# A change to a kernel

A Trainium2 kernel in raw Bass. Each change is traced through the code before it is run; then its result is given, and at the end why.

## The inputs

From the reference program:

~~~python
D_MODEL = 1024
BATCH = 1
SEQ = 1024
DEPTH = 1
D_MIX = D_MODEL
HEAD_DIM = 64
NSA_HEADS = 8
NSA_KV_HEADS = 2
NSA_GROUP = NSA_HEADS // NSA_KV_HEADS
D_NSA = NSA_HEADS * HEAD_DIM
D_KV = NSA_KV_HEADS * HEAD_DIM
D_CONV = D_MIX - D_NSA
CONV_GROUPS = D_CONV // HEAD_DIM
CONV_WIDTH = 3
N_BRANCH = 3
ROPE_THETA = 500000.0
ROT_DIM = HEAD_DIM // 4
CMP_LEN = 32
CMP_STRIDE = 16
CMP_HIDDEN = 2 * HEAD_DIM
SEL_BLOCK = 64
SEL_TOPK = 16
WINDOW = 512
Q_BLOCK = 64
EPS = 1e-6
NEG_INF = -1e30
FORCE_SCORE = 1e9
SPLIT_SIZES = (D_NSA, 6 * D_KV, N_BRANCH * NSA_HEADS, D_NSA, D_CONV, D_CONV, D_CONV, D_CONV)
D_IN = sum(SPLIT_SIZES)
SPLIT_POINTS = tuple(int(v) for v in np.cumsum(SPLIT_SIZES)[:-1])
kernel_name = "hybrid_nsa_shortconv_layer"
_drawn_inputs = setup_inputs
def setup_inputs(seed: int = 0) -> dict:
    key = jax.random.key(seed)
    ks = jax.random.split(key, 17)
    L = DEPTH
    def nrm(k, shape, scale):
        return jax.random.normal(k, shape, jnp.float32) * scale
    f_in = CMP_LEN * HEAD_DIM
    return {
        "x": nrm(ks[0], (BATCH, SEQ, D_MODEL), 1.0),
        "norm_w": 1.0 + nrm(ks[1], (L, D_MODEL), 0.01),
        "w_in": nrm(ks[2], (L, D_MODEL, D_IN), D_MODEL ** -0.5),
        "q_norm_w": 1.0 + nrm(ks[3], (L, HEAD_DIM), 0.01),
        "k_norm_w": 1.0 + nrm(ks[4], (L, N_BRANCH, HEAD_DIM), 0.01),
        "cmp_k_pos": nrm(ks[5], (L, CMP_LEN, HEAD_DIM), 0.02),
        "cmp_k_w1": nrm(ks[6], (L, f_in, CMP_HIDDEN), f_in ** -0.5),
        "cmp_k_b1": nrm(ks[7], (L, CMP_HIDDEN), 0.01),
        "cmp_k_w2": nrm(ks[8], (L, CMP_HIDDEN, HEAD_DIM), CMP_HIDDEN ** -0.5),
        "cmp_v_pos": nrm(ks[9], (L, CMP_LEN, HEAD_DIM), 0.02),
        "cmp_v_w1": nrm(ks[10], (L, f_in, CMP_HIDDEN), f_in ** -0.5),
        "cmp_v_b1": nrm(ks[11], (L, CMP_HIDDEN), 0.01),
        "cmp_v_w2": nrm(ks[12], (L, CMP_HIDDEN, HEAD_DIM), CMP_HIDDEN ** -0.5),
        "conv_w": nrm(ks[13], (L, CONV_WIDTH, D_CONV), CONV_WIDTH ** -0.5),
        "conv_b": nrm(ks[14], (L, D_CONV), 0.01),
        "w_out": nrm(ks[15], (L, D_MIX, D_MODEL), D_MIX ** -0.5),
    }
def setup_inputs(seed=0):
    import zlib
    import numpy as np
    out = dict(_drawn_inputs(seed))
    spreads = {}
    factors = {'norm_w': 6.551,
     'q_norm_w': 64.0,
     'k_norm_w': 64.0,
     'cmp_k_pos': 64.0,
     'cmp_k_b1': 64.0,
     'cmp_v_pos': 64.0,
     'cmp_v_b1': 200.0,
     'conv_b': 200.0,
     'cmp_k_w1': 7.113,
     'cmp_k_w2': 7.083,
     'cmp_v_w1': 6.85,
     'cmp_v_w2': 5.699}
    for name, (base, spread) in spreads.items():
        noise = np.random.default_rng([zlib.crc32(name.encode()), seed]).standard_normal(out[name].shape)
        drawn = base * np.exp(spread * noise) if base else spread * noise
        out[name] = __import__('jax').numpy.asarray(drawn.astype(out[name].dtype))
    for name, factor in factors.items():
        out[name] = (out[name] * factor).astype(out[name].dtype)
    return out
~~~

## The kernel

This version passes the check below. Parts that the changes do not touch are left out, as marked.

~~~python
from contextlib import ExitStack
import numpy as np
import concourse.bass as bass
from concourse import mybir
F32 = mybir.dt.float32
F32R = mybir.dt.float32r
BF16 = mybir.dt.bfloat16
U16 = mybir.dt.uint16
ALU = mybir.AluOpType
ACT = mybir.ActivationFunctionType
AX = mybir.AxisListType
P = 128
# ... lines 13 to 16 left out
HD = 64
# ... lines 18 to 148 left out
    for hf in range(2):
        assert step_of(16 * TILES.index(("cb", t, 2328 + P * t)) + 8 * hf + 7) >= c + 2 + 2 * hf
WOUT_STEP = step_of(OUT_0 - 9) + 1
LAST_STEPS = (output_step(2 * LAST) + 6, output_step(2 * LAST + 1))
def wout_at(k):
    return [j for j in range(2 * NK) if WOUT_STEP + j // 2 == k]
def wout_piece(j):
    n, k = divmod(j, NK)
    return KT_ORDER[k], slice(n * 512, (n + 1) * 512)
def transposes_until():
    tp, pt, at, pv = 1, 0, {}, {}
    for k in range(STEPS):
        n, t = turns_at(k)
        if n is not None:
            tp += len(t)
            pt += len(t)
            at[n], pv[n] = tp, pt
        if queries_at(k) is not None:
            tp += 1
    return at, pv
def hybrid_layer(nc: bass.Bass, x, xcm, wpack, wside, wout, normw, qnorm, knorm, par, const, maskc, out):
    with ExitStack() as ctx:
        def sb(name, shape, dt=F32, c=ctx):
            return c.enter_context(nc.sbuf_tensor(name, shape, dt))
        cst = sb("cst", [P, NC_])
        maskb = sb("maskb", [P, NB_], BF16)
        gate = sb("gate", [P, NT, 3 * HEADS])
        kend = sb("kend", [P, GROUPS, P + CB], F32R)
        vcmp = sb("vcmp", [P, GROUPS, P], F32R)
        nmax = sb("nmax", [P, 4, 2])
        psums = sb("psums", [P, 4, 2])
        precip = sb("precip", [P, 4, 2])
        prm = sb("prm", [P, NPAR])
        zeros = sb("zeros", [P, 512], BF16)
        nw = sb("nw", [P, NK])
        with ExitStack() as c:
            xlow = sb("xlow", [P, 4, SEQ], F32, c)
        kst = sb("kst", [P, 2, GROUPS, SEQ], F32R)
        val = sb("val", [P, 2, NT, GROUPS, P], F32R)
        mixn = sb("mixn", [P, 4, SEQ])
        with ExitStack() as c:
            xc = sb("xc", [P, 2, 16, P], F32R, c)
        mixc = sb("mixc", [P, 4, SEQ])
        qp = sb("qp", [P, 16 * 512])
        with ExitStack() as c:
            hh = sb("hh", [P, NK, SEQ], F32R, c)
            hl = sb("hl", [P, NK, SEQ], F32R, c)
        with ExitStack() as c:
            woh = sb("woh", [P, NK, DM], F32R, c)
            wol = sb("wol", [P, NK, DM], F32R, c)
            with ExitStack() as d:
                wh, wl = [None, None], [None, None]
                for s in (1, 0):
                    wh[s] = sb(f"wh{s}", [P, NK * (256 + 24 * s)], F32R, d)
                    wl[s] = sb(f"wl{s}", [P, NK * (256 + 24 * s)], F32R, d)
                sq = sb("sq", [P, 2, 512], F32, d)
                hnorm = sb("hnorm", [P, 4, HD], F32, d)
                w2h = sb("w2h", [P, 2, HD], F32R, d)
                w2l = sb("w2l", [P, 2, HD], F32R, d)
                stat = sb("stat", [P, 5, NSTAT], F32, d)
                qtmp = sb("qtmp", [P, 4 * 256], F32, d)
                hid = sb("hid", [P, 4, P], F32, d)
                ckr = sb("ckr", [P, 2, HD], F32, d)
                cksq = sb("cksq", [P, HD], F32, d)
                cktmp = sb("cktmp", [P, 4, ROT], F32, d)
                hbias = sb("hbias", [P, 2], F32, d)
            with ExitStack() as d:
                fh, fl = [None] * 3, [None] * 3
                for s in range(3):
                    fh[s] = sb(f"fh{s}", [P, 512], F32R, d)
                    fl[s] = sb(f"fl{s}", [P, 512], F32R, d)
                fraw = [sb(f"fraw{s}", [P, 512], F32, d) for s in range(2)]
            with ExitStack() as d:
                xo = [sb(f"xo{s}", [P, 512], F32, d) for s in range(2)]
                msh = sb("msh", [P, NK, P], F32R, d)
                msl = sb("msl", [P, NK, P], F32R, d)
                wor = [None, None] + [sb(f"wor{s}", [P, 512], F32, d) for s in (2, 3)]
                qd = sb("qd", [P, GH, 2, HD], F32, d)
                qh = sb("qh", [P, GH, P], F32R, d)
                ql = sb("ql", [P, GH, P], F32R, d)
# ... lines 229 to 234 stand in the diff
                with ExitStack() as f:
                    wor[0], wor[1] = (sb(f"wor{s}", [P, 512], F32, f) for s in (0, 1))
        with ExitStack() as c:
            pj = [c.enter_context(nc.psum_tensor(f"pj{s}", [P, 512], F32)) for s in range(4)]
            xt = [c.enter_context(nc.psum_tensor(f"xt{s}", [P, 512], F32)) for s in range(4)]
        with ExitStack() as c:
            sc = [c.enter_context(nc.psum_tensor(f"sc{s}", [P, 1024], F32)) for s in range(2)]
            tp = [c.enter_context(nc.psum_tensor(f"tp{s}", [P, 512], F32)) for s in range(2)]
            po = c.enter_context(nc.psum_tensor("po", [P, 512], F32))
            pf = c.enter_context(nc.psum_tensor("pf", [P, 512], F32))
        def sem(name):
            return ctx.enter_context(nc.semaphore(name))
        const_in, param_in, normw_in = sem("const_in"), sem("param_in"), sem("normw_in")
        x_in = [sem(f"x_in{s}") for s in range(NK + 3)]
        raw_in = [sem(f"raw_in{s}") for s in range(4)]
        scratch_set, zeros_set = sem("scratch_set"), sem("zeros_set")
        masks_in, w2_hi, w2_ready = sem("masks_in"), sem("w2_hi"), sem("w2_ready")
        x_sq, sq_added, sums_turned = sem("x_sq"), sem("sq_added"), sem("sums_turned")
        x_sum, x_std, r_ready = sem("x_sum"), sem("x_std"), sem("r_ready")
        rb_ready, rb_turned = sem("rb_ready"), sem("rb_turned")
        hh_ready, hl_ready, q_low = sem("hh_ready"), sem("hl_ready"), sem("q_low")
        xs_ready, hs_ready, ls_ready = sem("xs_ready"), sem("hs_ready"), sem("ls_ready")
        q_sums = sem("q_sums")
        wh_ready, wl_ready = sem("wh_ready"), sem("wl_ready")
        item_done, act_rel, dve_rel = sem("item_done"), sem("act_rel"), sem("dve_rel")
        sq_ready, sq_read = sem("sq_ready"), sem("sq_read")
        head_std = sem("head_std")
        th_ready, q_normed = sem("th_ready"), sem("q_normed")
        blocks_ready, xch_ready, xcl_ready = sem("blocks_ready"), sem("xch_ready"), sem("xcl_ready")
        hid_done, hid_pre, hid_tanh, hid_act = sem("hid_done"), sem("hid_pre"), sem("hid_tanh"), sem("hid_act")
        hdh_ready, hdl_ready, cmp_done = sem("hdh_ready"), sem("hdl_ready"), sem("cmp_done")
        ck_raw, ck_std, cv_hi, cv_ready = sem("ck_raw"), sem("ck_std"), sem("cv_hi"), sem("cv_ready")
        ck_sum = sem("ck_sum")
        keys_normed, kt_done, kt_hi, kt_ready = sem("keys_normed"), sem("kt_done"), sem("kt_hi"), sem("kt_ready")
        gate_raw, gate_tanh = sem("gate_raw"), sem("gate_tanh")
        dve_chain, pool_chain = sem("dve_chain"), sem("pool_chain")
        fraw_in = [sem(f"fraw_in{s}") for s in range(2)]
        fh_ready, fl_ready, half_used = sem("fh_ready"), sem("fl_ready"), sem("half_used")
        f_done, f_tanh, cz_done = sem("f_done"), sem("f_tanh"), sem("cz_done")
        f_free = [sem(f"f_free{s}") for s in range(2)]
        conv_first, conv_done = sem("conv_first"), sem("conv_done")
        wor_in = [sem(f"wor_in{s}") for s in range(4)]
        woh_ready, wol_ready = sem("woh_ready"), sem("wol_ready")
        qd_ready, qh_ready, kend_ready = sem("qd_ready"), sem("qh_ready"), sem("kend_ready")
        s_done, max_ready, exp_done = sem("s_done"), sem("max_ready"), sem("exp_done")
        recip_ready, factor_ready = sem("recip_ready"), sem("factor_ready")
        p_act, p_dve, cmp_scaled = sem("p_act"), sem("p_dve"), sem("cmp_scaled")
        tp_done, tp_read, pth_ready = sem("tp_done"), sem("tp_read"), sem("pth_ready")
        pv_done, ot_copied, o_read, mix_ready = sem("pv_done"), sem("ot_copied"), sem("o_read"), sem("mix_ready")
        msh_ready, msl_ready = sem("msh_ready"), sem("msl_ready")
        last_hi, last_lo = sem("last_hi"), sem("last_lo")
        out_done, out_ready, mixc_used = sem("out_done"), sem("out_ready"), sem("mixc_used")
        xo_in = [sem(f"xo_in{s}") for s in range(2)]
        stored = [sem(f"stored{s}") for s in range(2)]
        ident = cst[:, C_ID:C_ID + P]
        causal = lambda n: maskb[:, B_SEL + SEQ - n * P:B_SEL + SEQ]
        banded = maskb[:, B_WIN:B_CMP]
        blocked = maskb[:, B_CMP:NB_].rearrange("p (t c) -> p t c", t=NT)
        xch, xcl = xc[:, 0], xc[:, 1]
        hdh, hdl = kend[:, 0, 0:P], kend[:, 1, 0:P]
        tiles = lambda ap, t: ap[:, t * P:(t + 1) * P]
        raw = [qp[:, 512 * s:512 * (s + 1)] for s in range(4)]
        stage = qp[:, 4 * 512:8 * 512]
        qn = qp[:, 8 * 512:16 * 512].rearrange("p (t c) -> p t c", t=NT)
        krows = [mixn[:, 2:4, :].rearrange("p a s -> p (a s)"), stage]
        krows = [v.rearrange("p (t g u d) -> p t g u d", t=NT, g=GROUPS, u=2) for v in krows]
        blocks = [mixn[:, 2 * f:2 * f + 2, :] for f in range(2)]
        xsq = [mixn[:, 0, :], mixn[:, 1, :], mixn[:, 2, :]]
        sums = mixn[:, 0, :]
        rb = mixn[:, 1, :].rearrange("p (t c) -> p t c", t=NT)
        xk = lambda k: xlow[:, k, :] if k < 4 else mixc[:, k - 4, :]
        qbank = lambda t: pj[t] if t < 4 else xt[t - 4]
        cmp_bank = [xt[3][:, 0:HD], xt[2][:, 256:256 + HD]]
        tp_end, pv_end = transposes_until()
        first_item = [sum(items_of(a) for a in range(e)) for e in range(NE + 1)]
        releases, ra, rd = [], 0, 0
        kind_of = [kind for kind, *_ in ENTRIES for _ in range(ITEMS.get(kind, 4))]
        for kind, *_ in ENTRIES:
            for _ in range(ITEMS.get(kind, 4)):
                ra += kind in ("q", "kv", "kc")
                rd += kind in ("kv", "kc", "z")
# ... lines 316 to 493 left out
        def _(act):
            A = nc.scalar.activation
            def weights(p):
# ... lines 497 to 503 left out
                nc.scalar.copy(wh[s][:, c:c + w], raw[p % 4][:, 0:w]).then_inc(wh_ready, 1)
# ... lines 505 to 515 left out
            def scaled_hi(hf, ks):
                cols = slice(hf * 512, (hf + 1) * 512)
                act.wait_ge(item_done, first_item[E_KV1] + 4 * (hf + 1))
                for k in ks:
                    act.wait_ge(xs_ready, 8 * hf + k + 1)
                    nc.scalar.copy(hh[:, k, cols], xk(k)[:, cols]).then_inc(hs_ready, 1)
            def item(e, m):
# ... lines 523 to 526 left out
                if kind in ("q", "kv"):
# ... lines 528 to 530 left out
                    if kind == "q":
                        A(sq[:, tk % 2, :], bank[:, :], ACT.Square).then_inc(sq_ready, 1)
                        nc.scalar.copy(qn[:, m, :], bank[:, :]).then_inc(act_rel, 1)
# ... lines 534 to 541 left out
                elif kind == "kc":
                    f, hf = divmod(m, 2)
                    o, s = (0, 16) if hf == 0 else (496, 0)
                    nc.scalar.copy(blocks[f][0:HD, 0, hf * 512:(hf + 1) * 512], bank[0:HD, :])
                    nc.scalar.copy(blocks[f][HD:P, 0, o:o + 512 - s], bank[0:HD, s:512]).then_inc(act_rel, 1)
# ... lines 547 to 552 left out
            def key_hi(n, dst):
                act.wait_ge(kt_done, n + 1)
                nc.scalar.copy(dst, xt[n % 2][:, :]).then_inc(kt_hi, 1)
# ... lines 556 to 562 left out
            def block_hi(f):
# ... lines 564 to 568 left out
                for g in range(GROUPS):
                    nc.scalar.copy(o[:, :, g], v[:, :, g]).then_inc(xch_ready, 1)
            def half_hi(h):
                act.wait_ge(fraw_in[h % 2], 16 * (h // 2 + 1))
                half_free(act, h)
                nc.scalar.copy(fh[h % 3][:, :], fraw[h % 2][:, :]).then_inc(fh_ready, 1)
# ... lines 575 to 592 left out
            nc.scalar.copy(w2h[:, :, :], prm[:, P_W2:P_W2 + 128].rearrange("p (f d) -> p f d", f=2)).then_inc(w2_hi, 1)
# ... lines 594 to 613 left out
            def queries(u):
# ... lines 615 to 618 left out
                nc.scalar.copy(qh[:, :, :], tp[tpn % 2][:, :].rearrange("p (h q) -> p h q", h=GH)).then_inc(qh_ready, 1)
# ... lines 620 to 646 left out
            block_hi(1)
            act.wait_ge(cmp_done, 1)
            A(cksq[:, :], cmp_bank[0], ACT.Square).then_inc(ck_raw, 1)
            nc.scalar.copy(ckr[:, 0, :], cmp_bank[0]).then_inc(ck_raw, 1)
            act.wait_ge(ck_sum, 1)
            root(S_CK, 1, HD, ck_std)
            keys_hi(0, 4, 1)
            item(E_Z, 1)
            keys_hi(2, 4, 1)
            item(E_Z, 2)
            hidden(1)
            act.wait_ge(kt_done, 9)
            nc.scalar.copy(kend[:, :, P:P + CB], xt[0][:, 0:P].rearrange("p (g c) -> p g c", g=GROUPS)).then_inc(kt_hi, 1)
            for h in range(2):
                half_hi(h)
            item(E_Z, 3)
            act.wait_ge(cmp_done, 2)
            for g in range(GROUPS):
                for r in (0, CB):
                    ins = nc.scalar.copy(vcmp[r:r + CB, g, 0:HD], cmp_bank[1][g * HD:(g + 1) * HD, :])
            ins.then_inc(cv_hi, 1)
            act.wait_ge(gate_raw, NT)
            A(gate[:, :, :], gate[:, :, :], ACT.Tanh, scale=0.5).then_inc(gate_tanh, 1)
            half_hi(2)
            def side(f):
                kind, t, _ = TILES[f // 2]
                cols = slice(f % 2 * 512, (f % 2 + 1) * 512)
                if kind in ("z", "cz"):
                    act.wait_ge(f_done, f + 1)
                    if kind == "cz" and 2 * t + f % 2:
                        act.wait_ge(cz_done, 2 * t + f % 2)
                    if kind == "z" and f >= 1:
                        bank_free(act, f - 1)
                    A(th[:, :], side_bank(f), ACT.Tanh, scale=0.5).then_inc(f_tanh, 1)
                elif kind == "ch":
                    act.wait_ge(f_done, f + 1)
                    nc.scalar.copy(mixc[:, t, cols], side_bank(f)).then_inc(f_free[bank_of(f)], 1)
                elif kind == "cc" and f % 2 == 1:
                    bank_free(act, f - 1)
                    bank_free(act, f)
                    A(mixc[:, t, :], ub[:, 2:2 + SEQ], ACT.Identity, scale=prm[:, P_CW + 3 * t + 2:P_CW + 3 * t + 3],
                      bias=prm[:, P_CB + t:P_CB + t + 1]).then_inc(conv_first, 1)
            def exponentials(s):
                w, h = divmod(s, 4)
                i, g = UNITS[w // 2]
                act.wait_ge(max_ready, s + 1)
                if h == 0 and w >= 2:
                    act.wait_ge(tp_done, tp_end[w - 2])
                if w % 2 == 0:
                    o = sel_column(i)
                    A(sel_probs(i, h), sc[s % 2][:, o:o + (i + 1) * P], ACT.Exp, scale=-1.0,
                      bias=nmax[:, s % 4, 0:1], accum_out=psums[:, s % 4, 0:1]).then_inc(exp_done, 1)
                else:
                    e = end_column(i)
                    A(cmp_probs(i, h), sc[s % 2][:, e + P:e + P + CB], ACT.Exp, scale=-1.0,
                      bias=nmax[:, s % 4, 1:2], accum_out=psums[:, s % 4, 1:2])
                    A(win_probs(i, h), sc[s % 2][:, win_column(i):e + P], ACT.Exp, scale=-1.0,
                      bias=nmax[:, s % 4, 0:1], accum_out=psums[:, s % 4, 0:1]).then_inc(exp_done, 1)
            def prob_hi(kind):
                nonlocal tpn, ptn
                act.wait_ge(tp_done, tpn + 1)
                if ptn >= 2:
                    act.wait_ge(pv_done, ptn - 1)
                if kind == "c":
                    nc.scalar.copy(pth[ptn % 2][0:CB, :], tp[tpn % 2][0:CB, :])
                    nc.scalar.copy(pth[ptn % 2][CB:P, :], tp[tpn % 2][0:CB, :]).then_inc(pth_ready, 1)
                else:
                    nc.scalar.copy(pth[ptn % 2][:, :], tp[tpn % 2][:, :]).then_inc(pth_ready, 1)
                tpn += 1
                ptn += 1
            queries(0)
            side(0)
            for k in range(STEPS):
                _, turned = turns_at(k)
                if 1 <= k <= NS:
                    exponentials(k - 1)
                for kind, _ in turned[:1]:
                    prob_hi(kind)
                u = output_at(k)
                if u is not None:
# ... lines 727 to 735 stand in the diff
                for kind, _ in turned[1:]:
                    prob_hi(kind)
                s = k - 2
                if 0 <= s < NS and s % 4 in ACT_HEADS:
                    act.wait_ge(factor_ready, len(ACT_HEADS) * (s // 4) + ACT_HEADS.index(s % 4) + 1)
                    A(main_probs(s), main_probs(s), ACT.Copy, scale=precip[:, s % 4, 0:1]).then_inc(p_act, 1)
                for f in side_ends(k, 1):
                    if f < NF:
                        side(f)
                for h in halves_at(k):
                    half_hi(h)
                for j in wout_at(k):
                    kt, cols = wout_piece(j)
                    act.wait_ge(wor_in[j % 4], 16 * (j // 4 + 1))
                    act.wait_ge(f_done, NF - 1 if j < NK else NF)
                    nc.scalar.copy(woh[:, kt, cols], wor[j % 4][:, :]).then_inc(woh_ready, 1)
                m = mixn_half_at(k)
                if m is not None:
                    act.wait_ge(mix_ready, 2 * m + 2)
                    if m >= 1:
                        act.wait_ge(out_done, 2 * m)
                    nc.scalar.copy(msh[:, 0:4, :], mixn[:, :, m * P:(m + 1) * P]).then_inc(msh_ready, 1)
                if k in LAST_STEPS:
                    g = LAST_STEPS.index(k)
                    act.wait_ge(mix_ready, 2 * LAST + g + 1)
                    if g == 0:
                        act.wait_ge(out_done, 2 * LAST)
                    nc.scalar.copy(msh[:, 2 * g:2 * g + 2, :], mixn[:, 2 * g:2 * g + 2, LAST * P:]).then_inc(last_hi, 1)
                m = mixc_half_at(k)
                if m is not None:
                    if m == 0:
                        act.wait_ge(f_done, NF)
                        act.wait_ge(cz_done, 8)
                    else:
                        act.wait_ge(mixc_used, m)
                    nc.scalar.copy(msh[:, 4:8, :], mixc[:, :, m * P:(m + 1) * P]).then_inc(msh_ready, 1)
                if queries_at(k) is not None:
                    queries(queries_at(k))
        @block.vector
        def _(dve):
            V = nc.vector
            chain = 0
            def link(ins):
                nonlocal chain
                chain += 1
                ins.then_inc(dve_chain, 1)
                dve.wait_ge(dve_chain, chain)
            def inv_std(lo, n, width, ready, count):
                s = lambda r: stat[:, r, lo:lo + n]
                dve.wait_ge(ready, count)
                V.tensor_scalar(s(3), s(0), 1.0 / width, EPS, ALU.mult, ALU.add)
                link(V.reciprocal(s(2), s(1)))
                link(V.tensor_tensor(s(4), s(2), s(2), ALU.mult))
                link(V.scalar_tensor_tensor(s(4), s(4), -0.5, s(3), ALU.mult, ALU.mult))
                link(V.scalar_tensor_tensor(s(2), s(4), 1.5, s(2), ALU.add, ALU.mult))
            def rope(v, cos, sin, tmp):
                a, b = v[..., 0:ROT], v[..., ROT:2 * ROT]
                V.tensor_tensor(tmp[0], a, cos, ALU.mult)
                V.tensor_tensor(tmp[1], b, sin, ALU.mult)
                V.tensor_tensor(tmp[2], b, cos, ALU.mult)
                link(V.tensor_tensor(tmp[3], a, sin, ALU.mult))
                V.tensor_tensor(a, tmp[0], tmp[1], ALU.subtract)
                return V.tensor_tensor(b, tmp[2], tmp[3], ALU.add)
            def item(e, m):
                kind, _, _, idx = ENTRIES[e]
                n = first_item[e] + m
                bank = pj[n % 4]
                if kind == "q":
                    dve.wait_ge(sq_ready, m + 1)
                    V.tensor_reduce(stat[:, 0, 8 * m:8 * m + 8], sq[:, m % 2, :].rearrange("p (h d) -> p h d", h=8),
                                    AX.X, ALU.add).then_inc(sq_read, 1)
                    return
                if kind == "kv":
                    tk = NT + NT * idx + m
                    lo = S_KV + 16 * idx + 2 * m
                    dve.wait_ge(sq_ready, tk + 1)
                    V.tensor_reduce(stat[:, 0, lo:lo + 2], sq[:, tk % 2, 0:128].rearrange("p (h d) -> p h d", h=2),
                                    AX.X, ALU.add).then_inc(sq_read, 1)
                    dve.wait_ge(act_rel, releases[n][0])
                    raw_v = bank[:, 128:256].rearrange("p (g d) -> p g d", g=GROUPS)
# ... lines 816 to 829 left out
                elif kind == "z":
                    dve.wait_ge(th_ready, m + 1)
                    V.scalar_tensor_tensor(mixn[:, 2 * idx + f, cols], sq[:, 0, :], 1.0, bank[:, :], ALU.add, ALU.mult)\
# ... lines 833 to 842 left out
            def channel_add(k):
# ... lines 844 to 846 left out
                V.tensor_tensor(sums, sums, xsq[1 + k % 2], ALU.add).then_inc(sq_added, 1)
# ... lines 848 to 879 left out
            for hf in range(2):
                ins = V.tensor_reduce(stat[:, 0, S_X + 4 * hf:S_X + 4 * hf + 4],
                                      xt[hf][:, :].rearrange("p (t c) -> p t c", t=4), AX.X, ALU.add)
# ... lines 883 to 955 left out
            def hidden(f):
                dve.wait_ge(hid_done, f + 1)
                link(V.tensor_copy(hid[:, 1], xt[2][:, 0:P]))
                link(V.tensor_tensor(hid[:, 0], xt[2][:, P:2 * P], hid[:, 1], ALU.add))
                link(V.tensor_tensor(hbias[:, f:f + 1], hid[:, 0, CB - 1:CB], prm[:, P_B1 + f:P_B1 + f + 1], ALU.add))
                V.tensor_scalar(hid[:, 0], hid[:, 0], hbias[:, f:f + 1], None, ALU.add).then_inc(hid_pre, 1)
                dve.wait_ge(hid_tanh, f + 1)
                V.scalar_tensor_tensor(hid[:, 2], hid[:, 1], 1.0, hid[:, 0], ALU.add, ALU.mult).then_inc(hid_act, 1)
# ... lines 964 to 990 left out
            V.tensor_reduce(stat[:, 0, S_CK:S_CK + 1], cksq[:, :], AX.X, ALU.add).then_inc(ck_sum, 1)
# ... lines 992 to 1013 left out
            link(V.tensor_scalar(gate[:, :, :], gate[:, :, :], 0.5, 0.5, ALU.mult, ALU.add))
            g0 = gate[:, 0, :].rearrange("p (h b) -> p h b", b=3)[:, :, 0]
            link(V.tensor_scalar(g0, g0, cst[:, C_VALID:C_VALID + 1], None, ALU.mult))
            def side(f):
# ... lines 1018 to 1020 left out
                if kind == "z":
                    dve.wait_ge(f_tanh, f + 1)
                    V.scalar_tensor_tensor(mixn[:, t, cols], th[:, :], 1.0, side_bank(f), ALU.add, ALU.mult)\
# ... lines 1024 to 1030 left out
                            dve.wait_ge(conv_done, t)
                    V.tensor_tensor(ub[:, 2 + f % 2 * 512:2 + (f % 2 + 1) * 512], side_bank(f), mc, ALU.mult)\
                        .then_inc(f_free[bank_of(f)], 1)
                elif kind == "cb":
                    dve.wait_ge(f_done, f + 1)
                    if f % 2:
                        dve.wait_ge(conv_done, t + 1)
                    V.tensor_tensor(mc, side_bank(f), mc, ALU.mult).then_inc(f_free[bank_of(f)], 1)
                elif kind == "cz":
                    dve.wait_ge(f_tanh, 4 + 2 * t + f % 2 + 1)
                    V.scalar_tensor_tensor(th[:, :], th[:, :], 1.0, side_bank(f), ALU.add, ALU.mult)\
                        .then_inc(f_free[bank_of(f)], 1)
                    bank_free(dve, f)
                    V.scalar_tensor_tensor(mc, th[:, :], 0.5, mc, ALU.mult, ALU.mult).then_inc(cz_done, 1)
            def convolve(t, j):
                lo, tap = j // 2 * 512, 1 - j % 2
                y = mixc[:, t, lo:lo + 512]
                cw = prm[:, P_CW + 3 * t + tap:P_CW + 3 * t + tap + 1]
                if j == 0:
                    dve.wait_ge(conv_first, t + 1)
                ins = V.scalar_tensor_tensor(y, ub[:, tap + lo:tap + lo + 512], cw, y, ALU.mult, ALU.add)
                if j < 3:
                    link(ins)
                else:
                    ins.then_inc(conv_done, 1)
            def scale(s):
                w, h = divmod(s, 4)
                i, g = UNITS[w // 2]
                b = w % 2
                main = gate_of(s, 2 if b else 1)
                factor = precip[:, s % 4, 0:1]
                if b and w >= 3:
                    dve.wait_ge(cmp_scaled, 4 * (w // 2))
                dve.wait_ge(exp_done, s + 1)
                V.reciprocal(precip[:, s % 4, 0:1 + b], psums[:, s % 4, 0:1 + b]).then_inc(recip_ready, 1)
                dve.wait_ge(recip_ready, s + 1)
                if h in ACT_HEADS:
                    V.tensor_tensor(factor, factor, main, ALU.mult).then_inc(factor_ready, 1)
                else:
                    p = main_probs(s)
                    V.tensor_scalar(p, p, factor, main, ALU.mult, ALU.mult).then_inc(p_dve, 1)
            def masked_maxima(row, mask, most):
                return V.tensor_tensor_reduce(row, row, mask, -1.0, -NEG, ALU.add, ALU.min, most)
            def maxima(s):
                w, _ = divmod(s, 4)
                i, g = UNITS[w // 2]
                dve.wait_ge(s_done, s + 1)
                if w % 2 == 0:
                    o = sel_column(i)
                    masked_maxima(sc[s % 2][:, o:o + (i + 1) * P], causal(i + 1), nmax[:, s % 4, 0:1]).then_inc(max_ready, 1)
                else:
                    e = end_column(i)
                    masked_maxima(sc[s % 2][:, e + P:e + P + CB], blocked[:, i, :], nmax[:, s % 4, 1:2])
                    masked_maxima(sc[s % 2][:, win_column(i):e + P], banded if i >= WT else causal(i + 1),
                                  nmax[:, s % 4, 0:1]).then_inc(max_ready, 1)
            def prob_lo(kind):
                nonlocal tpn, ptn
                dve.wait_ge(pth_ready, ptn + 1)
                if kind == "c":
                    low = pth[ptn % 2][CB:P, :]
                    V.tensor_tensor(low, tp[tpn % 2][0:CB, :], low.bitcast(F32), ALU.subtract).then_inc(tp_read, 1)
                else:
                    V.tensor_tensor(ptl[ptn % 2][:, :], tp[tpn % 2][:, :], pth[ptn % 2][:, :].bitcast(F32),
                                    ALU.subtract).then_inc(tp_read, 1)
                tpn += 1
                ptn += 1
            def residual(c):
                dve.wait_ge(out_done, c + 1)
                dve.wait_ge(xo_in[c % 2], 16 * (c // 2 + 1))
                V.tensor_tensor(xo[c % 2][:, :], side_bank(NF + c), xo[c % 2][:, :], ALU.add).then_inc(out_ready, 1)
            queries(0)
            side(0)
            dve.wait_ge(masks_in, 16)
            for k in range(STEPS):
                if k < NS:
                    maxima(k)
                _, turned = turns_at(k)
                for kind, _ in turned[:1]:
                    prob_lo(kind)
                u = output_at(k)
# ... lines 1111 to 1118 stand in the diff
                    convolve(t, j)
                for f in side_ends(k, 0):
                    if f < NF:
                        side(f)
                for c in out_ends(k, 0):
                    residual(c)
                if u is not None:
                    i, g = UNITS[u]
                    dve.wait_ge(o_read, u + 1)
                    mx = mixn[:, 2 * g:2 * g + 2, i * P:(i + 1) * P]
                    V.scalar_tensor_tensor(mx, mx, 0.5, ot[:, :, :], ALU.mult, ALU.mult).then_inc(mix_ready, 1)
                for kind, _ in turned[1:]:
                    prob_lo(kind)
                for f in side_ends(k, 1):
                    if f < NF:
                        side(f)
                for c in out_ends(k, 1):
                    residual(c)
                if k == 1:
                    scale_q(1)
                if k == 2:
                    rotate_q(1)
                if k in LAST_STEPS:
                    g = LAST_STEPS.index(k)
                    dve.wait_ge(last_hi, g + 1)
                    V.tensor_tensor(msl[:, 2 * g:2 * g + 2, :], mixn[:, 2 * g:2 * g + 2, LAST * P:],
                                    msh[:, 2 * g:2 * g + 2, :].bitcast(F32), ALU.subtract).then_inc(last_lo, 1)
                if queries_at(k) is not None:
                    queries(queries_at(k))
        @block.tensor
        def _(pe):
            MM = nc.tensor.matmul
            def three(dst, lh, ll, rh, rl, start, stop):
                MM(dst, lh, rh, start=start, stop=False)
                MM(dst, lh, rl, start=False, stop=False)
                return MM(dst, ll, rh, start=False, stop=stop)
            def sums_transposes():
                pe.wait_ge(const_in, 16)
                pe.wait_ge(sq_added, NK - 1)
                for hf in range(2):
                    pe.wait_ge(act_rel, 5 + hf)
                    for j in range(4):
                        ins = nc.tensor.transpose(xt[hf][:, j * P:(j + 1) * P], tiles(sums, 4 * hf + j), ident)
                    ins.then_inc(sums_turned, 1)
            def rows_transposes():
                for hf in range(2):
                    pe.wait_ge(act_rel, 7 + hf)
                    pe.wait_ge(rb_ready, hf + 1)
                    for j in range(4):
                        ins = nc.tensor.transpose(xt[2 + hf][:, j * P:(j + 1) * P], rb[:, 4 * hf + j, :], ident)
                    ins.then_inc(rb_turned, 1)
            def query_weights(k):
                return slice(k % 4 * 512, (k % 4 + 1) * 512)
            def query_wide(k):
                c = query_weights(k)
                pe.wait_ge(wh_ready, k + 1)
                for t in range(NT):
                    if t == 0 or (k == 0 and t % 2 == 0):
                        pe.wait_ge(hh_ready, k + 4 if k else t // 2 + 1)
                    MM(qbank(t)[:, :], hh[:, k, t * P:(t + 1) * P], wh[k // 4][:, c], start=k == 0, stop=False)
                for t in range(NT):
                    if t == 0 or (k == 0 and t % 2 == 0):
                        pe.wait_ge(hl_ready, k + 4 if k else t // 2 + 1)
                    MM(qbank(t)[:, :], hl[:, k, t * P:(t + 1) * P], wh[k // 4][:, c], start=False, stop=False)
                pe.wait_ge(wl_ready, k + 1)
                for t in range(NT):
                    ins = MM(qbank(t)[:, :], hh[:, k, t * P:(t + 1) * P], wl[k // 4][:, c], start=False, stop=False)
                if k == 3:
                    ins.then_inc(q_low, 1)
            def query_tile(t):
                for k in range(Q_WIDE, NK):
                    if t == 0:
                        pe.wait_ge(wh_ready, k + 1)
                        pe.wait_ge(hh_ready, k + 4)
                        pe.wait_ge(wl_ready, k + 1)
                        pe.wait_ge(hl_ready, k + 4)
                    c = query_weights(k)
                    ins = three(qbank(t)[:, :], hh[:, k, t * P:(t + 1) * P], hl[:, k, t * P:(t + 1) * P],
                                wh[k // 4][:, c], wl[k // 4][:, c], False, k == NK - 1)
                ins.then_inc(item_done, 1)
# ... lines 1199 to 1378 left out
            def flush():
# ... lines 1380 to 1386 left out
                if first:
                    if n >= 2:
                        pe.wait_ge(o_read, n // 2)
                    else:
                        pe.wait_ge(cv_ready, 1)
                if kind == "c":
                    MM(po[:, :], vcmp[:, g, :], pth[pt % 2][:, :], start=False, stop=True).then_inc(pv_done, 1)
                    return
                v = val[:, "sw".index(kind), j, g, :]
                MM(po[:, :], v, pth[pt % 2][:, :], start=first, stop=False)
                MM(po[:, :], v, ptl[pt % 2][:, :], start=False, stop=False).then_inc(pv_done, 1)
# ... lines 1398 to 1488 left out
~~~

## The check

Each version is built for the chip and then run in the instruction-level simulator with its race detector on. The run must end, and the outputs must be finite and agree with the reference within bounds. A version can fail by a data race, a semaphore race, a deadlock, NaN or inf, wrong values, a read of memory that it has not written, or a refusal by the build. The simulator fills memory that was never written with NaN and refuses most reads of bytes that still belong to an earlier tile.

## Change 1, to the kernel above

~~~diff
--- before.py
+++ after.py
@@ -229,6 +229,7 @@
                 pth = [sb(f"pth{s}", [P, 512], F32R, d) for s in range(2)]
                 ptl = [sb(f"ptl{s}", [P, 512], F32R, d) for s in range(2)]
                 ot = sb("ot", [P, 2, P], F32, d)
+                oc = sb("oc", [P, 512], F32, d)
                 th = sb("th", [P, 512], F32, d)
                 with ExitStack() as f:
                     ub = sb("ub", [P, SEQ + 2], F32, f)
@@ -727,9 +728,7 @@
                     act.wait_ge(pv_done, pv_end[2 * u + 1])
                     if u >= 1:
                         act.wait_ge(mix_ready, u)
-                    o4 = po[:, :].rearrange("p (a b q) -> p a b q", a=2, b=2)
-                    nc.scalar.copy(ot[0:HD, :, :], o4[HD:P, :, 0, :])
-                    nc.scalar.copy(ot[HD:P, :, :], o4[0:HD, :, 1, :]).then_inc(ot_copied, 1)
+                    nc.scalar.copy(oc[:, :], po[:, :]).then_inc(ot_copied, 1)
                 for f in side_ends(k, 0):
                     if f < NF:
                         side(f)
@@ -1111,8 +1110,9 @@
                 if u is not None:
                     o4 = po[:, :].rearrange("p (a b q) -> p a b q", a=2, b=2)
                     dve.wait_ge(ot_copied, u + 1)
-                    V.tensor_tensor(ot[0:HD, :, :], o4[0:HD, :, 0, :], ot[0:HD, :, :], ALU.add)
-                    V.tensor_tensor(ot[HD:P, :, :], o4[HD:P, :, 1, :], ot[HD:P, :, :], ALU.add).then_inc(o_read, 1)
+                    c4 = oc[:, :].rearrange("p (a b q) -> p a b q", a=2, b=2)
+                    V.tensor_tensor(ot[0:HD, :, :], o4[0:HD, :, 0, :], c4[HD:P, :, 0, :], ALU.add)
+                    V.tensor_tensor(ot[HD:P, :, :], o4[HD:P, :, 1, :], c4[0:HD, :, 1, :], ALU.add).then_inc(o_read, 1)
                 if 1 <= k <= NS:
                     scale(k - 1)
                 for t, j in conv_pieces_at(k):
~~~

### Trace

1. Hunks in order.
- Allocation: `oc` `[P, 512]` F32, 2048 bytes per partition, is placed between `ot` and `th`. `th`, `ub` and the `wor0`/`wor1` that share `ub`'s bytes move up.
- ACT, output of unit `u`: two half copies from `po` into `ot` become one copy of all of `po` into `oc`; `ot_copied` still rises by 1.
- DVE: the two adds keep `o4` from `po`, and take the second input from `c4` (a view of `oc`) on the other partition half. `o_read` still rises by 1.

2. Are the values the same? Before, `ot[0:HD]` received `o4[HD:P, :, 0, :]`, then `o4[0:HD, :, 0, :]` was added. Now the sum is `o4[0:HD, :, 0, :]` plus `c4[HD:P, :, 0, :]`, and `c4` equals `o4`. The upper half is likewise `o4[HD:P, :, 1, :]` plus `c4[0:HD, :, 1, :]`. Shapes are 64 x 2 x 128 throughout. The arithmetic agrees.

3. Are the operands legal? Each add has one PSUM input and one SBUF input, with starts 0 and 64, then 64 and 0. The Trainium skill's VectorE page refuses differing starts, and describes the hang, for two SBUF inputs; only one lies in SBUF here. The PSUM page allows at most one PSUM tensor input, which holds. The ACT copy reads one 2 KiB bank and writes 512 fp32 words to SBUF.

4. `oc` and `ot` over the trips.
- u=0: ACT waits `pv_done`, fills `oc`, `ot_copied`=1. DVE waits 1, adds, `o_read`=1. The multiply waits `o_read` 1 and raises `mix_ready` to 1.
- u=1: ACT waits `mix_ready` 1 before overwriting `oc`. That increment follows the DVE adds of unit 0. DVE then waits `ot_copied` 2, which lies behind `mix_ready` 1, so its write of `ot` follows the unit 0 multiply.
- u=7 and the last unit repeat this with 7 or u in place of 1. Every byte of `oc` is written before DVE reads it.

5. `po`: ACT reads, then DVE reads after `ot_copied`, and PE begins unit n//2 after `pe.wait_ge(o_read, n // 2)`. No two engines meet in the bank.

6. What does the shift put on top of what? The scopes reuse addresses, so offsets are counted from the start of `d`, with `NK`=8 (1024/128) and four heads per group.
- First scope: `wh1` 0, `wl1` 8960, `wh0` 17920, `wl0` 26112 to 34304, `sq` 34304 to 38400, `hnorm` to 39424, `w2h` to 39936, `w2l` to 40448, then `stat`, `qtmp` and the rest.
- Third scope: `xo` 0, `msh` 4096, `msl` 8192, `wor2/3` 12288, `qd` 16384, `qh` 18432, `ql` 20480, `pth` 22528, `ptl` 26624, `ot` 30720, end 31744.
- Before: `th` 31744, `ub` 33792 to 37896. Now: `oc` 31744, `th` 33792 to 35840, `ub` 35840 to 39944.
The end stays under `stat` at 40448, and the first scope reaches further, so the peak does not grow. The second scope is 16384 bytes, so `fh`, `fl`, `fraw` lie below `qd` and are untouched.

7. Does the new `th` collide with live `sq`? `sq[:, 0]` covers 34304 to 36352 and is read by DVE in the early z items. ACT first writes `th` in `side(0)`, after `queries(0)`. ACT's `queries` copies a turned `tp`, and DVE calls its own `queries(0)` late, after its gate work. The printed names `qd_ready`, `qh_ready` suggest the chain DVE to PE to ACT, which places `th` after the last read of `sq`. The waits inside `queries` are left out. `th` already lay in `wl0` before, so the 512 bytes of `wl0` bring no new partner.

8. Does the new `ub` collide? Its bulk is written by DVE in the cc halves. The z halves come first (`f_tanh` offset 4), and a `ch` tile feeds `mixc` before cc. `hnorm` at 38400 may still serve `rotate_q(1)` at k == 2; that call is on DVE, and a cc half would come later in the steps. `w2h` and `w2l` end with `cmp_done` 2, which ACT awaits before the steps. The two pad columns of `ub` move from `wl0`'s tail to `sq[:, 0]`; the line that clears them is left out, so its order against the last z read is not shown. `wor0/1` move with `ub`, and their loads are left out too.

9. Weighing: values, legality and the waits around `oc` close on printed lines. The riskiest new access is ACT's overwrite of `oc`, closed by `act.wait_ge(mix_ready, u)`. What remains open is the moved `th` and `ub` over `sq` and `hnorm`, where no printed line shows a fault. The forecast is a pass, with a data race on the moved tiles as the alternative.

Verdict before the run: it passes the check (chance of passing: 75 in 100).

### Result

The version failed with a data race.

~~~text
RaceCondition: Single-core race (core 0)
WRITE(th) without proper synchronization with prior op READ(sq) which is DVE instruction #214, but this WRITE is only synchronized with DVE instructions through #213.
Prior Instruction I-2733 : DVE TensorScalarPtr wait:S[th_ready]>=4 out=[dt.float32@mixn_set+1536:[[4096, 128], [1, 512]]] in=[dt.float32@sq_set:[[1024, 128], [1, 512]], 1, dt.float32@pj3_set:[[512, 128], [1, 512]]] op0=AluOpType.add reverse0=False op1=AluOpType.mult reverse1=False apply_transpose=False is_tensor_scalar_addr=False is_scalar_tensor_tensor=True is_tensor_tensor_scan=False negate_second_output=False  update:S[dve_rel]++1
Current Instruction I-1130 : ACT Activation wait:S[f_done]>=1 out=[dt.float32@th_set:[[512, 128], [1, 512]]] in=[dt.float32@pf_set:[[512, 128], [1, 512]], 0, 0.5, 0] func=ActivationFunctionType.Tanh  update:S[f_tanh]++1
~~~

## Trying a fix

The prior op is the DVE z item with `th_ready` >= 4, reading `sq[:, 0]`. The current op is ACT's first `Tanh` into `th`, in `side(0)`, waiting `f_done` >= 1. That wait orders it behind DVE #213, while the read is #214. By the sizes of step 6, `oc` before `th` moved `th` from 31744 to 33792, so its end, 35840, passes the start of `sq`, 34304. Step 7 saw this overlap but assumed a chain through the queries that does not cover the read. A repair has to restore the bytes of `th`. `ub` and `wor0`/`wor1` moved by the same slip, so placing `oc` directly after `th` would leave them shifted. After `ub`, inside its scope, `oc` moves nothing, and `wor0`/`wor1` stay below it.

~~~diff
--- before.py
+++ after.py
@@ -230,8 +230,8 @@
                 ptl = [sb(f"ptl{s}", [P, 512], F32R, d) for s in range(2)]
                 ot = sb("ot", [P, 2, P], F32, d)
-                oc = sb("oc", [P, 512], F32, d)
                 th = sb("th", [P, 512], F32, d)
                 with ExitStack() as f:
                     ub = sb("ub", [P, SEQ + 2], F32, f)
+                    oc = sb("oc", [P, 512], F32, f)
                 with ExitStack() as f:
                     wor[0], wor[1] = (sb(f"wor{s}", [P, 512], F32, f) for s in (0, 1))
~~~

`th` returns to 31744 and `ub` to 33792. `wor0`/`wor1` end at 37888, below `oc`, which runs from 37896 to 39944, or slightly higher with padding, still under `stat`. The new risk is `oc` over the tail of `sq`, `hnorm`, `w2h` and `w2l`. Its first write follows `max_ready` counts raised after DVE's `rotate_q(1)`, and `cmp_done` 2. Only a left-out late user of `hnorm` could still race, so a pass is likely. Chance of passing: 88 in 100.

The patched version passed the check.

The run confirms that `th` off the bytes of `sq` ends the race; the patched version was not run on a chip. It cures the fault, adds no wait and keeps the change. Moving `ub`, `wor0` and `wor1` back was not tested alone. "That wait orders it" goes beyond the message, which names no ordering wait. "has to restore the bytes" is too strong: a later order would do. "Only a left-out late user of `hnorm`" is narrower than the printed lines allow: uses of `sq`, `w2h` and `w2l` also stand in left-out lines. That the new `oc` comes after the last use of these bytes therefore rests on the pass and not on printed lines alone.

## Why change 1 failed

The Trainium skill's overview gives the rule: engines run in parallel, and unsynchronised access to the same memory is a real hazard. The shared part is 1536 bytes, 384 of 512 columns. Before the change `th` lay wholly inside `wl0` and shared no byte with `sq`, so these two accesses needed no order. A chip could lose the last early z item's tanh values and put wrong numbers in `mixn`; how often is not run.

The trace in hindsight. Step 7 found the right overlap, then settled it on names: `qd_ready`, `qh_ready` "suggest the chain DVE to PE to ACT". No printed increment or wait makes ACT's `queries(0)` depend on a DVE instruction after the z items, and the message shows that none does.

The printed code pointed the other way. For a z half, `bank_free` in ACT's `side` applies only for `f >= 1`. The PSUM scopes put `tp` over `xt[0]` and `xt[1]`, and `pf` over `xt[3]`. The last z item holds `pj3`, which lies under `sc[1]`. Its `dve_rel` therefore guards a bank that neither the turned queries nor `side(0)` uses, so the reuse of the banks that these two use gives no order either.

The patched version has `ub` back at 33792, so it does not meet step 8's worry over `ub`. Step 9 did keep the moved `th` open, with a data race there as the alternative, but it named the `oc` overwrite as the riskiest access, when the new partner of `th` was.

To carry over. When an inserted buffer shifts its neighbours inside an overlapping scope, list each shifted buffer's new byte partners and find in the code an order, by a wait, a chain of waits or an explicit drain, from the last access of the old buffer to the first write of the new one, also where both are on one engine such as DVE. A chain guessed from semaphore names does not close the overlap.
